# A change to a kernel

A Trainium2 kernel in raw Bass. Each change is traced through the code before it is run; then its result is given, and at the end why.

## The inputs

From the reference program:

~~~python
D_MODEL = 1024
BATCH = 1
SEQ = 512
DEPTH = 2
DEC_BATCH = 8
DEC_SEQ = 1
PAST_LEN = 4096
PAGE_SIZE = 128
N_MIXERS = 2
N_S5 = (DEPTH + 1) // 2
N_HG = DEPTH // 2
S5_GROUP = 16
S5_GROUPS = D_MODEL // S5_GROUP
S5_STATE = 64
S5_DT_MIN = 0.001
S5_DT_MAX = 0.1
HG_DK = 128
HG_HEADS = D_MODEL // HG_DK
HG_DV = D_MODEL // HG_HEADS
HG_WIDTH = HG_HEADS * HG_DK
HG_CHUNK = 64
N_MEM = 256
MEM_HEADS = 4
MEM_HD = D_MODEL // MEM_HEADS
FFN_DIM = 2816
EPS = 1e-6
kernel_name = "hybrid_s5_hgrn2_macaron_memxattn_step"
~~~

The reference program's inputs, by name, type and shape:

~~~text
x_prompt: float32 [1, 512, 1024]
x_sample: float32 [8, 1, 1024]
mem_prompt: float32 [1, 256, 1024]
state_s5_re: float32 [1, 8, 64, 64]
state_s5_im: float32 [1, 8, 64, 64]
state_hgrn: float32 [1, 8, 8, 128, 128]
cache_mem_k: float32 [2, 8, 256, 4, 256]
cache_mem_v: float32 [2, 8, 256, 4, 256]
ffn1_norm: float32 [2, 1024]
ffn1_w_in: float32 [2, 1024, 5632]
ffn1_w_out: float32 [2, 2816, 1024]
mix_norm: float32 [2, 1024]
xattn_norm: float32 [2, 1024]
mem_norm: float32 [2, 1024]
xattn_w_q: float32 [2, 1024, 1024]
xattn_w_kv: float32 [2, 1024, 2048]
xattn_w_o: float32 [2, 1024, 1024]
ffn2_norm: float32 [2, 1024]
ffn2_w_in: float32 [2, 1024, 5632]
ffn2_w_out: float32 [2, 2816, 1024]
s5_a_re: float32 [1, 64, 64]
s5_a_im: float32 [1, 64, 64]
s5_log_dt: float32 [1, 64]
s5_b_re: float32 [1, 64, 64, 16]
s5_b_im: float32 [1, 64, 64, 16]
s5_c_re: float32 [1, 64, 16, 64]
s5_c_im: float32 [1, 64, 16, 64]
s5_d: float32 [1, 64, 16]
s5_w_glu: float32 [1, 1024, 2048]
hg_w_in: float32 [1, 1024, 4096]
hg_lb_logits: float32 [2, 1024]
hg_norm: float32 [1, 128]
hg_w_out: float32 [1, 1024, 1024]
final_norm: float32 [1024]
~~~

## The kernel

This version passes the check below. Parts that the changes do not touch are left out, as marked.

~~~python
import math
import numpy as np
import concourse.bass as bass
from concourse import mybir
F32 = mybir.dt.float32
F32R = mybir.dt.float32r
I32 = mybir.dt.int32
ALU = mybir.AluOpType
ACT = mybir.ActivationFunctionType
AX = mybir.AxisListType
P = 128
D = 1024
KD = D // P
SEQ = 512
NS = 8
NT = SEQ + NS
HT = NT // 2
DEPTH = 2
FFN = 2816
FH = FFN // P // 2
# ... lines 21 to 24 left out
NJ = SG // 2
# ... lines 26 to 29 left out
HH = 8
HC = 64
NHC = SEQ // HC
LEVELS = (32, 16, 8)
# ... lines 34 to 38 left out
    def link(self, ins):
        ins.then_inc(self.sem, 1)
        self.n += 1
        self.eng.wait_ge(self.sem, self.off + self.n)
# ... lines 43 to 51 left out
class Groups:
# ... lines 53 to 64 left out
    def emptied_of(self, eng, what, a):
        q = self.at(what, a)
        eng.wait_ge(self.emptied[self.groups[q][2]], self.before(q + 1, self.groups[q][2]))
    def first(self, what):
        return next(q for q, g in enumerate(self.groups) if g[0] == what)
    def at(self, what, a):
        return next(q for q, g in enumerate(self.groups) if g[:2] == (what, a))
# ... lines 72 to 88 left out
def trunk_kernel(nc, i_, o_):
    ST = streams()
    first_pair, at_pair = {}, 0
    for name, layer, pairs, _ in ST:
        first_pair[name, layer] = at_pair
# ... lines 94 to 101 left out
    def at(name, shape, dtype, offset):
        return nc.alloc_sbuf_tensor_at(name, shape, dtype, offset=offset)
    base = (nc.sbuf_base + 63) // 64 * 64
    TILE = NT * 4
# ... lines 106 to 123 left out
    w_hi = at("w_hi", [P, 2, FH, P], F32R, o_wh)
    w_lo = at("w_lo", [P, 2, FH, P], F32R, o_wl)
    h_hi = at("h_hi", [P, FH, NT], F32R, o_hid)
    h_lo = at("h_lo", [P, FH, NT], F32R, o_hid + FH * TILE)
# ... lines 128 to 191 left out
    hgF = at("hgF", [P, NT], F32, c); c += TILE
    hgQ = [at(f"hgQ{e}", [P, NT], F32, c + e * TILE) for e in range(2)]; c += 2 * TILE
    hgK = [at(f"hgK{e}", [P, NT], F32, c + e * TILE) for e in range(2)]; c += 2 * TILE
# ... lines 195 to 203 left out
    chunk_start = at("chunk_start", [P, SEQ], F32, c); c += 2048
    hgS = at("hgS", [P, NT], F32, c); c += TILE
    sS = [at(f"sS{e}", [P, NS, P], F32, c + 4096 * e) for e in range(2)]; c += 8192
    assert c <= o_kv + 12288
    hS = at("hS", [P, NHC, P], F32, o_kv + 12288)
    lvl = [at(f"lvl{u}", [P, SEQ], F32, o_hid + KD * TILE + 2048 * u) for u in range(len(LEVELS))]
    assert KD * TILE + 2048 * len(LEVELS) <= FH * TILE
    hO = at("hO", [P, KD, NT], F32, o_hid + FH * TILE)
# ... lines 212 to 214 left out
    bC = at("bC", [P, SEQ], F32, c); c += 2048
    assert c <= o_hid + 2 * FH * TILE
    sRow = at("sRow", [P, 2, P], F32, o_small + 2048 + TILE)
    rT = at("rT", [P, NT // 4], F32, o_small + 2048 + 4 * TILE)
    c = o_small + 1024
    lbv = at("lbv", [P, 6, HH], F32, c); c += 192
    fS = [at(f"fS{e}", [P, NS], F32, c + 32 * e) for e in range(2)]; c += 64
    ebt = [at(f"ebt{e}", [P, NHC], F32, c + 32 * e) for e in range(2)]; c += 64
# ... lines 223 to 251 left out
    decay = at("decay", [P, NJ], F32, c); c += 128
# ... lines 253 to 273 left out
    lin = nc.alloc_psum_tensor("lin", [P, 2, 2, 512], F32)
# ... lines 275 to 289 left out
    lo_ready = sem("lo_ready")
    chunk_done = sem("chunk_done")
    used = [sem("used0"), sem("used1")]
# ... lines 293 to 298 left out
    h_hi_done = sem("h_hi_done")
    h_lo_done = sem("h_lo_done")
    dve_step, act_step, pool_step = sem("dve_step"), sem("act_step"), sem("pool_step")
    f_out = sem("f_out")
# ... lines 303 to 318 left out
    for l in range(DEPTH):
        xa.append(dict(fill=sem(f"xa_fill{l}"), void={"dve": sem(f"xa_void_dve{l}"), "act": sem(f"xa_void_act{l}")},
                       max=sem(f"xa_max{l}"), prob=sem(f"xa_prob{l}"), pv=sem(f"xa_pv{l}"), o_hi=sem(f"xa_o_hi{l}")))
    for name in ("zeros", "s_max", "s_prob", "rows", "clear"):
        xa[0][name] = xa[1][name] = sem("xa_" + name)
    keys_in = [sem(f"keys_in{q}") for q in range(12)]
# ... lines 325 to 331 stand in the diff
    in_tr, in_evac = sem("in_tr"), {"dve": sem("in_evac_dve"), "act": sem("in_evac_act")}
    squares_act = sem("squares_act")
    mem_squares, mem_root, mem_normed = sem("mem_squares"), sem("mem_root"), sem("mem_normed")
# ... lines 335 to 363 left out
    def over_pairs(eng, n, body, hook=None):
        name, layer, pairs, _ = ST[n]
        p0 = first_pair[name, layer]
# ... lines 367 to 382 left out
    def hidden_before(n):
        return sum(from_hidden(s_[0]) for s_ in ST[:n])
    def number(name, layer=0):
        return next(n for n, s_ in enumerate(ST) if s_[:2] == (name, layer))
    def gate_base(n):
        per = {"ffn1_in0": FH, "ffn1_in1": FH, "ffn2_in0": FH, "ffn2_in1": FH, "hg_in": 2 * HH}
        return sum(per.get(s_[0], 0) for s_ in ST[:n])
# ... lines 390 to 393 left out
    def wait(eng, semaphore, value):
        if isinstance(value, int) and value <= 0:
            return
        eng.wait_ge(semaphore, value)
# ... lines 398 to 422 left out
    XAG = [Groups(made, xa[l]["fill"], xa[l]["void"], banks=6) for l in range(DEPTH)]
# ... lines 424 to 428 left out
    XA_SCALE = 1.0 / math.sqrt(D // MH)
# ... lines 430 to 447 left out
    HG = Groups(made, hg["fill"], {"dve": hg["void_dve"], "act": hg["void_act"]}, banks=4)
    def hg_bank(q):
        return mis[:, q % 4, :]
    EXPS, DECAYS = 3 + len(LEVELS), 3 + len(LEVELS)
# ... lines 452 to 519 left out
    with block:
        @block.sync
        def _(sp):
# ... lines 523 to 593 left out
            def s5_loads():
                sp.wait_ge(chunk_done, 2 * first_pair["ffn1_out1", 0])
# ... lines 596 to 640 left out
            def s5_states_out():
# ... lines 642 to 646 left out
                sp.wait_ge(s5_fin, 2)
                for q, name in enumerate(("s5_re_s", "s5_im_s")):
                    rows = o_[name][0].rearrange("b (j g) p -> (b j) (g p)", g=2)
# ... lines 650 to 658 stand in the diff
                    sp.wait_ge(hg["s_out"], 16 * (h - 1))
                    sp.wait_ge(hg["fill"], HG.at("S", h - 2) + 1)
                elif h == 0:
                    sp.wait_ge(chunk_done, 2 * first_pair["hg_in", 1])
                    for e in range(2):
                        sp.wait_ge(kv_kout[e], 16 * KD // 2 * DEPTH)
                sp.dma_start(sS[h % 2][:], i_["state_hgrn"][0, :, h].rearrange("b k v -> k b v")).then_inc(rows_in[h % 2], 16)
# ... lines 666 to 694 left out
            def stream(n):
                def body(p, i, first, last):
# ... lines 697 to 700 left out
                    for j in range(2):
                        column, src = weights(n, i, j)
                        if ST[n][0] == "glu" and not (first or last):
                            if j == 0:
                                sp.wait_ge(lo_ready, 2 * p)
                        else:
                            wait(sp, lo_ready, 2 * p + j - 1)
# ... lines 708 to 713 left out
                        if first and j == 1 and ST[n][0] == "hg_out":
                            for h in range(HH - 2, HH):
                                states(h)
                            sp.wait_ge(hg["s_out"], 16 * HH)
# ... lines 718 to 745 left out
        def _(pool):
# ... lines 747 to 800 left out
            def squares(n, r):
# ... lines 802 to 906 left out
            def rotations():
                link = step.link
                both, c, s_ = wave[:, 0:2], wave[:, 0], wave[:, 1]
# ... lines 910 to 981 left out
            def hg_in():
# ... lines 983 to 1014 left out
        def _(act):
            step = Chain(act, act_step)
            def split(p, j, kt):
                if kt is None:
                    return
                act.wait_ge(raw_arrived[j], 16 * (p + 1))
                wait(act, chunk_done, 2 * p + j - 1)
                act.activation(w_hi[:, j, 0:kt, :], raw[:, j, 0:kt, :], ACT.Copy).then_inc(hi_ready, 1)
            def root(r):
                act.wait_ge(sums_done, r + 1)
                act.activation(two(t1[:]), mis[:, 0:2, 0:HT], ACT.Sqrt, bias=eps[:, 0:1],
                               scale=1.0 / D).then_inc(root_done, 1)
            def gain_hi(m, row):
                act.activation(tile(a_hi, m), tile(xT, m), ACT.Copy,
                               scale=vec[:, bass.ds(row + m, 1)]).then_inc(a_hi_done, 1)
# ... lines 1030 to 1127 left out
            def attend(layer):
                G, X = XAG[layer], xa[layer]
                for q, (what, a, owner) in enumerate(G.groups):
# ... lines 1131 to 1149 left out
                    elif what == "S":
# ... lines 1151 to 1154 left out
                        for t in range(2):
                            u = 2 * h + e
                            ins = act.activation(pP[:, u % 4, t, :], bank[:, t * NM:(t + 1) * NM], ACT.Exp,
                                                 bias=nmx[:, u, t:t + 1], scale=XA_SCALE, accum_out=den[:, u, t:t + 1])
# ... lines 1159 to 1170 left out
            def s5_sines():
                act.wait_ge(s5_phase, 1)
                act.activation(sm[:, 4, :], sm[:, 3, :], ACT.Sin).then_inc(s5_sin, 1)
                act.activation(sm[:, 5, :], sm[:, 3, :], ACT.Sin, scale=0.5).then_inc(s5_sin, 1)
            def s5():
# ... lines 1176 to 1178 left out
                act.activation(two(sqt[:]), mis[:, 0:2, 0:HT], ACT.Sqrt, bias=eps[:, 0:1],
                               scale=1.0 / D).then_inc(root_done, 1)
                kv_split(0, 1)
                act.wait_ge(s5_rot_out, 16 * 4)
                def packed(f):
# ... lines 1184 to 1187 left out
                    act.activation(sZ[:, f % 2, CS - 1, YC:UC], u32[:, f, SEQ:NT], ACT.Copy).then_inc(s5_z_act, 1)
                for kind, q in S5_ORDER:
# ... lines 1190 to 1225 left out
                    act.activation(dst, src, ACT.Copy).then_inc(s5_void["act"], 1)
                    if what == "Y":
                        for k in GELU_AFTER.get(a[0], ()):
                            G.emptied_of(act, "y", (k, 1))
# ... lines 1230 to 1232 left out
                for k in range(KD):
                    act.activation(h_hi[:, k, :], u32[:, k, :], ACT.Copy).then_inc(h_hi_done, 1)
            def hg_in():
                G, x, p0 = HG, hidden_before(number("hg_out", 1)), first_pair["hg_in", 1]
                POOLS = 2 + len(LEVELS)
                for h in range(HH + 3):
                    g, e, d, p, b = h - 1, h - 2, h - 3, p0 + 2 * h, h % 2
                    if h < HH:
                        split(p, 1, KD)
                    if 0 <= e < HH:
                        q = G.at("S", e)
                        act.wait_ge(hg["fill"], q + 1)
                        act.activation(sRow[:].rearrange("p a b -> p (a b)"), hg_bank(q)[:, 0:2 * P], ACT.Copy)\
                            .then_inc(hg["void_act"], 1)
                    if 0 <= g < HH:
                        for what, dst in (("V", vTok), ("K", kTok)):
                            q = G.at(what, g)
                            act.wait_ge(hg["fill"], q + 1)
                            act.activation(dst[:].rearrange("p a b -> p (a b)"), hg_bank(q), ACT.Copy)\
                                .then_inc(hg["void_act"], 1)
                    if h < HH:
                        if h == 0:
                            root(norm_of["hg_in", 1])
                            split(p + 1, 0, KD)
                            act.wait_ge(hg["lb"], 1)
# ... lines 1258 to 1264 stand in the diff
                        act.activation(hgK[b][:], t3[:], ACT.Sigmoid, scale=-1.0).then_inc(f_out, 1)
                    if 0 <= d < HH:
                        G.emptied_of(act, "R", (d, 1))
                        act.activation(h_hi[:, d, :], hO[:, d, :], ACT.Copy).then_inc(h_hi_done, 1)
                    if 0 <= e < HH:
                        G.emptied_of(act, "T", e)
                        G.emptied_of(act, "O", (e, 1))
                        if e:
                            act.wait_ge(hg["fill"], G.at("N", e - 1) + 1)
                        act.activation(hgS[:], hO[:, e, :], ACT.Square).then_inc(hg["squares"], 1)
# ... lines 1275 to 1280 stand in the diff
                    if 0 <= e < HH:
                        q = G.at("N", e)
                        act.wait_ge(hg["fill"], q + 1)
                        if e:
                            act.wait_ge(hg["fill"], G.at("R", (e - 1, 1)) + 1)
# ... lines 1286 to 1307 stand in the diff
                            act.activation(lvl[u][:], lvl[u][:], ACT.Exp).then_inc(hg["exps"], 1)
                        act.wait_ge(hg["decay"], DECAYS * h + 2 + len(LEVELS))
                        act.activation(dgK[:], dgQ[:], ACT.Exp, scale=-1.0)
                        act.activation(dgQ[:], dgQ[:], ACT.Exp).then_inc(hg["exps"], 1)
# ... lines 1312 to 1317 stand in the diff
                    if 0 <= g < HH:
                        for odd in range(2):
                            q = G.at("O", (g, odd))
                            act.wait_ge(hg["fill"], q + 1)
                            act.activation(hO[:, g, 0:SEQ].rearrange("p (t a c) -> p t a c", a=2, c=HC)[:, :, odd],
                                           hg_bank(q)[:, 0:SEQ // 2].rearrange("p (t c) -> p t c", c=HC), ACT.Copy)\
                                .then_inc(hg["void_act"], 1)
            def stream(n):
                name, layer, pairs, kt = ST[n]
                r, after, g0 = norm_of.get((name, layer)), gain_after.get((name, layer)), gate_base(n)
                def body(p, i, first, last):
# ... lines 1329 to 1335 stand in the diff
                            split(p + 1, 0, tiles_of(n, p, 1, last))
                        if is_in(name) and j == 0:
                            act.wait_ge(used[0], p + 1)
                            act.activation(t2[:], t1[:], ACT.Silu).then_inc(gate_out, 1)
                        elif is_in(name):
                            act.wait_ge(used[1], p + 1)
                            act.activation(tile(h_hi, i), t3[:], ACT.Copy).then_inc(h_hi_done, 1)
                        if name == "glu" and j == 0:
                            act.wait_ge(chunk_done, 2 * p + 1)
                            if not first:
                                act.wait_ge(used[1], p)
                            act.activation(two(t2[:]), lslot(0), ACT.Sigmoid).then_inc(used[0], 1)
                        if after is not None and is_out(name):
                            act.wait_ge(used[j], p + 1)
                            gain_hi(2 * i + j, NORM_ROW[after])
                        elif after is not None and j == 1:
                            if first and name == "glu":
                                act.wait_ge(s5_state_out, 16 * 6)
                            act.wait_ge(used[1], p + 1)
# ... lines 1355 to 1367 left out
        def _(dve):
            step = Chain(dve, dve_step)
            def split(p, j, kt):
                if kt is None:
                    return
                dve.wait_ge(hi_ready, 2 * p + j + 1)
                dve.tensor_tensor(w_lo[:, j, 0:kt, :], raw[:, j, 0:kt, :], w_hi[:, j, 0:kt, :].bitcast(F32),
                                  ALU.subtract).then_inc(lo_ready, 1)
            def gain_lo(m, r):
                dve.wait_ge(a_hi_done, KD * split_norms.index(r) + m + 1)
                dve.scalar_tensor_tensor(out=tile(a_lo, m), in0=tile(xT, m),
                                         scalar=vec[:, bass.ds(NORM_ROW[r] + m, 1)],
                                         in1=tile(a_hi, m).bitcast(F32), op0=ALU.mult,
                                         op1=ALU.subtract).then_inc(a_lo_done, 1)
            def reciprocal(r):
                dve.wait_ge(root_done, r + 1)
                step.link(dve.reciprocal(rstd[:], t1[:]))
            dve.wait_ge(vec_tr, 1)
            dve.tensor_copy(vec[:], lin[:, 0, 0, 0:NVEC]).then_inc(vec_done, 1)
# ... lines 1387 to 1397 left out
            def attend(layer):
                G, X, link = XAG[layer], xa[layer], step.link
                dve.wait_ge(used[1], first_pair["xo", layer])
                dve.memset(lin[:, 1, 0, 0:NM], 0.0).then_inc(X["clear"], 1)
# ... lines 1402 to 1576 left out
            def scan(half):
# ... lines 1578 to 1605 left out
                dve.nop().then_inc(s5_scanned, 1)
            def sample_states():
# ... lines 1608 to 1616 left out
                dve.nop().then_inc(s5_sampled, 1)
            def lower_bound_difference():
# ... lines 1619 to 1621 left out
                dve.tensor_tensor(lbv[:, 1], l1, lbv[:, 4], ALU.subtract).then_inc(hg["lb_diff"], 1)
            def lower_bound():
# ... lines 1624 to 1629 left out
                dve.nop().then_inc(hg["lb"], 1)
            def hg_in():
                G, link, x, p0 = HG, step.link, hidden_before(number("hg_out", 1)), first_pair["hg_in", 1]
# ... lines 1633 to 1635 left out
                def causal(g, u):
                    q = G.at("A", (g, u))
                    dve.wait_ge(hg["fill"], q + 1)
                    if u:
                        dve.wait_ge(hg["void_dve"], G.before(q, "dve"))
# ... lines 1641 to 1645 left out
                        dst, m = halves(attn[:], level), halves(m, level)
                        m = m.to_broadcast([P, 4, HC // (2 * level), level])
                        src = hg_bank(q)[:, 0:2 * HC].rearrange("p (q b t) -> p q b t", q=4, t=level)
                    dve.copy_predicated(dst, m, src).then_inc(hg["void_dve"], 1)
                for h in range(HH + 3):
                    g, e, d, p, b = h - 1, h - 2, h - 3, p0 + 2 * h, h % 2
                    if h < HH:
                        split(p, 1, KD)
                    if 0 <= d < HH:
                        for half in range(2):
                            q, cols = G.at("R", (d, half)), slice(half * HT, (half + 1) * HT)
                            dve.wait_ge(hg["fill"], q + 1)
                            dve.tensor_tensor(hO[:, d, cols], hO[:, d, cols], hg_bank(q)[:, 0:HT], ALU.mult)\
                                .then_inc(hg["void_dve"], 1)
                    if h < HH:
                        if h == 0:
                            reciprocal(norm_of["hg_in", 1])
                            split(p + 1, 0, KD)
                        dve.wait_ge(chunk_done, 2 * p + 1)
                        wait(dve, f_out, h)
                        dve.tensor_tensor(two(t3[:]), lslot(0), two(rstd[:]), ALU.mult).then_inc(used[0], 1)
                    if 0 <= g < HH:
                        if g:
                            dve.wait_ge(hg["fill"], G.at("O", (g - 1, 1)) + 1)
# ... lines 1670 to 1673 left out
                    if 0 <= e < HH:
                        q = G.at("T", e)
                        dve.wait_ge(hg["fill"], q + 1)
                        dve.tensor_copy(hO[:, e, SEQ:NT], hg_bank(q)[:, 0:NS]).then_inc(hg["void_dve"], 1)
                    if 0 <= e < HH:
                        dve.wait_ge(hg["squares"], e + 1)
                        link(dve.scalar_tensor_tensor(out=hO[:, e, :], in0=hgG[e % 2][:], scalar=vec[:, V_HG:V_HG + 1],
                                                      in1=hO[:, e, :], op0=ALU.mult, op1=ALU.mult))
# ... lines 1682 to 1687 stand in the diff
                            dve.wait_ge(hg["s_decay"], 2 * (h - 1))
                        dve.tensor_tensor(two(hgQ[b][:]), lslot(1), two(rstd[:]), ALU.mult).then_inc(used[1], 1)
                        dve.wait_ge(f_out, h + 1)
                        dve.tensor_scalar(fS[b][:], hgF[:, SEQ:NT], lbv[:, 5, h:h + 1], lbv[:, 4, h:h + 1],
                                          ALU.mult, ALU.add)
                        dve.wait_ge(gate_out, g0 + 2 * h + 1)
# ... lines 1694 to 1714 stand in the diff
                            dve.tensor_tensor(w[:, :, 1], c[:, :, 1], edge, ALU.subtract)
                            dve.tensor_tensor(w[:, :, 0], edge, c[:, :, 0], ALU.subtract).then_inc(hg["decay"], 1)
                        c, w = (t.rearrange("p (b t) -> p b t", t=8) for t in (bC[:], dgQ[:]))
                        dve.tensor_tensor(w, c, c[:, :, 3:4].to_broadcast([P, SEQ // 8, 8]), ALU.subtract)\
                            .then_inc(hg["decay"], 1)
# ... lines 1720 to 1725 stand in the diff
                        dve.wait_ge(hg["fill"], G.at("D", (g, 1)) + 1)
                        for n in range(NHC):
                            add = hg_bank(G.at("D", (g, n % 2)))[:, (n // 2) * P:(n // 2 + 1) * P]
                            if n == 0:
                                link(dve.tensor_copy(hS[:, 0], add))
# ... lines 1731 to 1740 stand in the diff
                            dve.wait_ge(hg["s_decay"], 2 * g + f + 1)
                            dve.wait_ge(hg["fill"], q + 1)
                            for u in range(4):
                                s_ = 4 * f + u
                                ins = dve.scalar_tensor_tensor(
# ... lines 1746 to 1756 stand in the diff
                        dve.tensor_tensor(dgK[:], dgK[:], hgK[b][:, 0:SEQ], ALU.mult).then_inc(hg["scaled_dve"], 1)
                        dve.wait_ge(chunk_done, 2 * p + 4)
                        dve.tensor_tensor(two(hgG[b][:]), lslot(1), two(rstd[:]), ALU.mult).then_inc(used[1], 1)
                        dve.wait_ge(gate_out, g0 + 2 * h + 2)
                        dve.tensor_tensor(hgG[b][:], hgG[b][:], t2[:], ALU.mult).then_inc(gated, 1)
            def stream(n):
                name, layer, pairs, kt = ST[n]
                r, after, g0 = norm_of.get((name, layer)), gain_after.get((name, layer)), gate_base(n)
                h0 = hidden_before(n)
                def hidden_lo(i):
                    dve.wait_ge(h_hi_done, h0 + i + 1)
                    dve.tensor_tensor(tile(h_lo, i), t3[:], tile(h_hi, i).bitcast(F32), ALU.subtract)\
                        .then_inc(h_lo_done, 1)
                def body(p, i, first, last):
                    inner = not (first or last or unrolled(n))
# ... lines 1772 to 1778 stand in the diff
                            split(p + 1, 0, tiles_of(n, p, 1, last))
                        if name == "glu" and j == 0:
                            continue
                        dve.wait_ge(chunk_done, 2 * p + j + 1)
                        m = 2 * i + j
                        if is_in(name) and j == 0:
                            wait(dve, gate_out, g0 + i)
                            dve.tensor_tensor(two(t1[:]), lslot(0), two(rstd[:]), ALU.mult).then_inc(used[0], 1)
                            if not first:
                                hidden_lo(i - 1)
                        elif is_in(name):
                            step.link(dve.tensor_tensor(two(t4[:]), lslot(1), two(rstd[:]), ALU.mult))
                            dve.wait_ge(gate_out, g0 + i + 1)
                            dve.tensor_tensor(t3[:], t4[:], t2[:], ALU.mult).then_inc(used[1], 1)
                            if last:
                                hidden_lo(i)
                        elif name == "glu":
                            dve.wait_ge(used[0], p + 1)
                            step.link(dve.tensor_tensor(two(t3[:]), lslot(1), two(t2[:]), ALU.mult))
                            dve.tensor_tensor(tile(xT, i), tile(xT, i), t3[:], ALU.add).then_inc(used[1], 1)
# ... lines 1799 to 1802 left out
                        elif name == "xq":
                            dve.tensor_tensor(twotile(qT, m), lslot(j), two(rstd[:]), ALU.mult).then_inc(used[j], 1)
                        else:
                            scale = 0.5 if name[:3] == "ffn" else 1.0
                            dve.scalar_tensor_tensor(out=twotile(xT, m), in0=lslot(j), scalar=scale,
                                                     in1=twotile(xT, m), op0=ALU.mult, op1=ALU.add)\
                                .then_inc(used[j], 1)
# ... lines 1810 to 1836 left out
        def _(pe):
            pe.wait_ge(consts_done, 4)
            pe.wait_ge(vrows_loaded, 16 * 9)
            pe.transpose(lin[:, 0, 0, 0:P], vrows[:], ident[:]).then_inc(vec_tr, 1)
            for t in range(4):
                pe.wait_ge(rows_in[t], 16)
# ... lines 1843 to 2011 left out
            def s5():
# ... lines 2013 to 2018 left out
                for kind, q in S5_ORDER:
# ... lines 2020 to 2090 left out
                    elif what == "y":
                        f, e = a
                        if e == 0:
                            for g in range(2):
                                G.emptied_of(pe, "Y", (f, g))
# ... lines 2096 to 2100 left out
            def hg_group(what, a):
                G = HG
                q = G.at(what, a)
# ... lines 2104 to 2110 stand in the diff
                                        hgQ[a % 2][:, SEQ + b:SEQ + b + 1].to_broadcast([P, 32]), sS[a % 2][:, b, :],
                                        start=True, stop=True)
                elif what == "T":
                    G.emptied_of(pe, "S", a)
                    for f in range(2):
                        ins = pe.matmul(bank[:, 4 * f:4 * (f + 1)], sRow[:, f, :], ident[:, 0:P:32], start=True, stop=True)
                elif what == "V" or what == "K":
                    if what == "K":
                        pe.wait_ge(hg["scaled_pool"], (2 + len(LEVELS)) * a + 1 + len(LEVELS))
                    else:
                        pe.wait_ge(used[0], first_pair["hg_in", 1] + 2 * a + 2)
# ... lines 2122 to 2124 left out
                elif what == "A":
# ... lines 2126 to 2128 left out
                    else:
                        pe.wait_ge(hg["scaled_dve"], h + 1)
# ... lines 2131 to 2145 left out
                else:
                    pe.wait_ge(hg["squares"], a + 1)
# ... lines 2148 to 2150 left out
                ins.then_inc(hg["fill"], 1)
            def hg_increments(h):
# ... lines 2153 to 2157 left out
                for t in range(4):
                    for odd in range(2):
# ... lines 2160 to 2162 left out
                        if t == 3:
                            ins.then_inc(hg["fill"], 1)
            def hg_outputs(h):
                G, e = HG, h % 2
# ... lines 2167 to 2169 left out
                G.emptied_of(pe, "A", (h, len(LEVELS)))
                G.emptied_of(pe, "V", h)
                for n in range(NHC):
# ... lines 2173 to 2179 stand in the diff
                    for v in range(2):
                        values = slice(HC * v, HC * (v + 1))
                        ins = pe.matmul(hg_bank(q + n % 2)[values, t * HC:(t + 1) * HC], hS[:, n - 1, values],
                                        inQ[e][:, n * HC:(n + 1) * HC], start=False, stop=True, skip_group_check=True)
                    if n >= NHC - 2:
                        ins.then_inc(hg["fill"], 1)
            def hg_roots(h):
                G = HG
# ... lines 2188 to 2190 left out
                pe.wait_ge(hg["inverse"], h + 1)
                for f in range(2):
                    for half in range(2):
                        c, rows = 2 * half + f, slice(HC * half, HC * (half + 1))
                        ins = pe.matmul(hg_bank(q + half)[:, f * NT // 4:(f + 1) * NT // 4],
                                        ident[rows, 32 * c:32 * c + 1].to_broadcast([HC, P]), rT[rows, :],
                                        start=True, stop=True)
# ... lines 2198 to 2204 stand in the diff
                    if h < HH:
# ... lines 2206 to 2211 stand in the diff
                        hg_group("V", g)
                        hg_group("K", g)
                        for u in range(len(LEVELS)):
                            hg_group("A", (g, u))
                    if older:
# ... lines 2217 to 2222 stand in the diff
                        hg_group("N", e)
                    if h < HH:
                        chunk(p + 1, 0, False)
                    if mine:
                        hg_increments(g)
                        hg_group("B", (g, 0))
                        hg_group("B", (g, 1))
                    if h < HH:
                        chunk(p + 1, 1, False)
                    if mine:
# ... lines 2233 to 2238 stand in the diff
                r = norm_of.get((name, layer))
                hidden = from_hidden(name)
                x_hi, x_lo = (h_hi, h_lo) if hidden else (a_hi, a_lo)
                if hidden:
                    x_done, x0 = h_lo_done, hidden_before(n)
                else:
                    r_in = next(norm_of[k_] for k_ in reversed([s_[:2] for s_ in ST[:n + 1]]) if k_ in norm_of)
                    x_done, x0 = a_lo_done, KD * split_norms.index(r_in)
                def chunk(p, j, first):
                    pe.wait_ge(lo_ready, 2 * p + j + 1)
                    wait(pe, used[j], p)
                    for ks in (range(kt - 1), range(kt - 1, kt)) if first else (range(kt),):
                        for half in range(2):
                            cols = slice(half * HT, (half + 1) * HT)
                            for k in ks:
                                if first and half == 0:
                                    pe.wait_ge(x_done, x0 + k + 1)
                                for u, (w, x) in enumerate(((w_hi, x_hi), (w_hi, x_lo), (w_lo, x_hi))):
                                    ins = pe.matmul(lin[:, j, half, 0:HT], w[:, j, k, :], x[:, k, cols],
                                                    start=k == 0 and u == 0, stop=k == kt - 1 and u == 2)
                    ins.then_inc(chunk_done, 1)
                    if first and r == 0:
                        first_sums()
# ... lines 2262 to 2267 stand in the diff
                    hg_in(chunk)
                else:
                    over_pairs(pe, n, body, hook)
# ... lines 2271 to 2277 left out
            for q in range(10):
                t, half = q // 2, q % 2
                wait(pe, y_evac, q - 1)
# ... lines 2281 to 2299 left out
    arrays, ins, outs = {}, {}, {}
# ... lines 2301 to 2303 left out
        ins[name] = nc.dram_tensor(f"in_{name}_dram", a.shape, _mybir.dt.from_np(a.dtype), kind="ExternalInput").ap()
# ... lines 2305 to 2309 left out
~~~

## The check

Each version is built for the chip and then run in the instruction-level simulator with its race detector on. The run must end, and the outputs must be finite and agree with the reference within bounds. A version can fail by a data race, a semaphore race, a deadlock, NaN or inf, wrong values, a read of memory that it has not written, or a refusal by the build. The simulator fills memory that was never written with NaN and refuses most reads of bytes that still belong to an earlier tile. The race detector takes semaphore waits and drains, with what follows from them, as order. Queue order serves between TensorE's matmuls and transposes, except in the row-tile case below; on another engine it does not order a compute instruction's write after an earlier compute instruction's read, whatever the distance. It also counts as data races, when nothing orders them, two engines on one PSUM bank and 32-partition quadrant, reads included; two matmuls from different row tiles of one tiling mode into one bank and quadrant; and two Pool instructions in which different Q7 cores both read or both write the same 16 partitions, the cores being counted from each operand's start partition. A wait on an engine's compute instruction covers its earlier compute instructions. Most reads of SBUF or PSUM bytes last written under another tensor's name are refused, padding included.

## Change 1, to the kernel above

~~~diff
--- before.py
+++ after.py
@@ -325,7 +325,7 @@
     values_in = [sem(f"values_in{q}") for q in range(7)]
     hg = {name: sem("hg_" + name) for name in
           ("fill", "void_dve", "void_act", "lb_diff", "lb_exp", "lb", "consts", "log", "decay", "exps", "scaled_pool",
-           "scaled_dve", "state", "state_out", "s_decay", "s_state", "s_out", "squares", "inverse")}
+           "scaled_dve", "state_out", "s_decay", "s_out", "squares", "inverse")}
     rows_in = [sem(f"rows_in{b}") for b in range(NS)]
     consts_done = sem("consts_done")
     vec_tr, vec_done = sem("vec_tr"), sem("vec_done")
@@ -650,9 +650,9 @@
                     for e in range(2):
                         sp.dma_start(rows[e * P:(e + 1) * P, :], hrow[:, q, e, :]).then_inc(s5_state_out, 16)
             def states(h):
-                sp.wait_ge(hg["state"], h + 1)
+                HG.emptied_of(sp, "D", (h, 1))
                 sp.dma_start(o_["hg_p"][0, 0, h], hS[:, NHC - 1, :]).then_inc(hg["state_out"], 16)
-                sp.wait_ge(hg["s_state"], 2 * (h + 1))
+                HG.emptied_of(sp, "B", (h, 1))
                 sp.dma_start(o_["hg_s"][0, :, h].rearrange("b k v -> k b v"), sS[h % 2][:]).then_inc(hg["s_out"], 16)
             def sample_states_in(h):
                 if h >= 2:
@@ -1258,7 +1258,7 @@
                         act.wait_ge(used[0], p + 1)
                         wait(act, gated, 2 * h)
                         if h >= 2:
-                            act.wait_ge(hg["s_state"], 2 * (h - 1))
+                            G.emptied_of(act, "B", (h - 2, 1))
                             act.wait_ge(hg["scaled_pool"], POOLS * (h - 1))
                             act.wait_ge(hg["scaled_dve"], h - 1)
                         act.activation(hgF[:], t3[:], ACT.Sigmoid)
@@ -1275,6 +1275,11 @@
                     if h < HH:
                         if h:
                             split(p + 1, 0, KD)
+                        act.wait_ge(f_out, h + 1)
+                        act.activation(hgK[b][:], hgK[b][:], ACT.Copy, scale=lbv[:, 5, h:h + 1])
+                        wait(act, hg["decay"], DECAYS * h)
+                        act.activation(bC[:], hgF[:, 0:SEQ], ACT.Ln, bias=lbv[:, 4, h:h + 1],
+                                       scale=lbv[:, 5, h:h + 1]).then_inc(hg["log"], 1)
                         act.wait_ge(used[1], p + 1)
                         act.activation(t2[:], hgQ[b][:], ACT.Sigmoid).then_inc(gate_out, 1)
                         split(p + 1, 1, KD)
@@ -1286,22 +1291,9 @@
                         act.activation(rT[:], hg_bank(q)[:, 0:NT // 4], ACT.Sqrt, bias=eps[:, 0:1], scale=1.0 / P)\
                             .then_inc(hg["void_act"], 1)
                     if h < HH:
-                        act.wait_ge(f_out, h + 1)
-                        act.activation(hgK[b][:], hgK[b][:], ACT.Copy, scale=lbv[:, 5, h:h + 1])
-                        wait(act, hg["decay"], DECAYS * h)
-                        act.activation(bC[:], hgF[:, 0:SEQ], ACT.Ln, bias=lbv[:, 4, h:h + 1],
-                                       scale=lbv[:, 5, h:h + 1]).then_inc(hg["log"], 1)
-                    if 0 <= g < HH:
-                        act.wait_ge(rows_in[g % 2], 16 * (1 + g // 2 + 1))
-                        for s_ in range(NS):
-                            ins = act.activation(sS[g % 2][:, s_], sS[g % 2][:, s_], ACT.Copy, scale=fS[g % 2][:, s_:s_ + 1])
-                            if s_ % 4 == 3:
-                                ins.then_inc(hg["s_decay"], 1)
-                    if h < HH:
-                        split(p + 2, 0, KD)
                         act.wait_ge(hg["decay"], DECAYS * h + 1)
                         if h >= 2:
-                            act.wait_ge(hg["state"], h - 1)
+                            G.emptied_of(act, "D", (h - 2, 1))
                         act.activation(ebt[b][:], bC[:].rearrange("p (n t) -> p n t", t=HC)[:, :, HC - 1], ACT.Exp)
                         for u in range(len(LEVELS)):
                             act.wait_ge(hg["decay"], DECAYS * h + 2 + u)
@@ -1312,6 +1304,17 @@
                         act.wait_ge(hg["decay"], DECAYS * (h + 1))
                         act.activation(outK[:], outK[:], ACT.Exp).then_inc(hg["exps"], 1)
                         act.activation(inQ[b][:], bC[:], ACT.Exp).then_inc(hg["exps"], 1)
+                    if 0 <= g < HH:
+                        act.wait_ge(rows_in[g % 2], 16 * (1 + g // 2 + 1))
+                        for s_ in range(NS):
+                            ins = act.activation(sS[g % 2][:, s_], sS[g % 2][:, s_], ACT.Copy, scale=fS[g % 2][:, s_:s_ + 1])
+                            if s_ % 4 == 3:
+                                ins.then_inc(hg["s_decay"], 1)
+                    if h < HH:
+                        split(p + 2, 0, KD)
+                    if h == HH:
+                        split(p, 1, KD)
+                    if h < HH:
                         act.wait_ge(used[1], p + 2)
                         act.wait_ge(gated, 2 * h + 1)
                         act.activation(t2[:], hgG[b][:], ACT.Sigmoid).then_inc(gate_out, 1)
@@ -1329,7 +1332,7 @@
                     for j in range(2):
                         if name == "glu" and first and j == 0:
                             act.wait_ge(kv_mm, KV)
-                        if j == 0 or not first or r is None:
+                        if (j == 0 or not first or r is None) and not (name == "hg_out" and first and j == 0):
                             split(p + j, 1 - j, tiles_of(n, p, j, last))
                         if j == 0 and first and r is not None:
                             root(r)
@@ -1682,6 +1685,12 @@
                     if h < HH:
                         if h:
                             split(p + 1, 0, KD)
+                        dve.wait_ge(hg["log"], h + 1)
+                        if h:
+                            dve.wait_ge(hg["fill"], G.at("K", g) + 1)
+                        link(dve.tensor_scalar(bC[:], bC[:], -20.0, None, ALU.max))
+                        link(dve.tensor_tensor_scan(bC[:], chunk_start[:], bC[:], 0.0, ALU.mult, ALU.add))
+                        dve.nop().then_inc(hg["decay"], 1)
                         dve.wait_ge(chunk_done, 2 * p + 2)
                         if h >= 2:
                             dve.wait_ge(hg["scaled_pool"], POOLS * (h - 1))
@@ -1694,21 +1703,7 @@
                         dve.tensor_tensor(hgQ[b][:], hgQ[b][:], t2[:], ALU.mult).then_inc(gated, 1)
                     if 0 <= g < HH:
                         causal(g, len(LEVELS))
-                    if 0 <= e < HH:
-                        G.emptied_of(dve, "N", e)
-                        dve.reciprocal(rT[:], rT[:]).then_inc(hg["inverse"], 1)
-                    if 0 <= d < HH:
-                        dve.wait_ge(h_hi_done, x + d + 1)
-                        dve.tensor_tensor(h_lo[:, d, :], hO[:, d, :], h_hi[:, d, :].bitcast(F32), ALU.subtract)\
-                            .then_inc(h_lo_done, 1)
                     if h < HH:
-                        split(p + 1, 1, KD)
-                        dve.wait_ge(hg["log"], h + 1)
-                        if h:
-                            dve.wait_ge(hg["fill"], G.at("K", g) + 1)
-                        link(dve.tensor_scalar(bC[:], bC[:], -20.0, None, ALU.max))
-                        link(dve.tensor_tensor_scan(bC[:], chunk_start[:], bC[:], 0.0, ALU.mult, ALU.add))
-                        dve.nop().then_inc(hg["decay"], 1)
                         for u, level in enumerate(LEVELS):
                             c, w = (t.rearrange("p (b a t) -> p b a t", a=2, t=level) for t in (bC[:], lvl[u][:]))
                             edge = c[:, :, 0, level - 1:level].to_broadcast([P, SEQ // (2 * level), level])
@@ -1720,6 +1715,15 @@
                         c, w = (t.rearrange("p (b t) -> p b t", t=HC) for t in (bC[:], outK[:]))
                         dve.tensor_tensor(w, c[:, :, HC - 1:HC].to_broadcast([P, NHC, HC]), c, ALU.subtract)\
                             .then_inc(hg["decay"], 1)
+                        split(p + 1, 1, KD)
+                    if 0 <= e < HH:
+                        G.emptied_of(dve, "N", e)
+                        dve.reciprocal(rT[:], rT[:]).then_inc(hg["inverse"], 1)
+                    if 0 <= d < HH:
+                        dve.wait_ge(h_hi_done, x + d + 1)
+                        dve.tensor_tensor(h_lo[:, d, :], hO[:, d, :], h_hi[:, d, :].bitcast(F32), ALU.subtract)\
+                            .then_inc(h_lo_done, 1)
+                    if h < HH:
                         dve.wait_ge(chunk_done, 2 * p + 3)
                         dve.tensor_tensor(two(hgV[b][:]), lslot(0), two(rstd[:]), ALU.mult).then_inc(used[0], 1)
                     if 0 <= g < HH:
@@ -1731,10 +1735,11 @@
                                 continue
                             if n == NHC - 1 and g:
                                 dve.wait_ge(hg["state_out"], 16 * g)
-                            link(dve.scalar_tensor_tensor(out=hS[:, n], in0=hS[:, n - 1], scalar=ebt[g % 2][:, n:n + 1],
-                                                          in1=add, op0=ALU.mult, op1=ALU.add))
-                        dve.nop().then_inc(hg["state"], 1)
-                        dve.nop().then_inc(hg["void_dve"], 2)
+                            ins = dve.scalar_tensor_tensor(out=hS[:, n], in0=hS[:, n - 1], scalar=ebt[g % 2][:, n:n + 1],
+                                                           in1=add, op0=ALU.mult, op1=ALU.add)
+                            if n < NHC - 1:
+                                link(ins)
+                        ins.then_inc(hg["void_dve"], 2)
                     if 0 <= g < HH:
                         for f in range(2):
                             q = G.at("B", (g, f))
@@ -1746,11 +1751,11 @@
                                     out=sS[g % 2][:, s_], in0=hg_bank(q)[:, u * P:(u + 1) * P],
                                     scalar=hgK[g % 2][:, SEQ + s_:SEQ + s_ + 1], in1=sS[g % 2][:, s_],
                                     op0=ALU.mult, op1=ALU.add)
-                            link(ins)
-                            dve.nop().then_inc(hg["void_dve"], 1)
-                            dve.nop().then_inc(hg["s_state"], 1)
+                            ins.then_inc(hg["void_dve"], 1)
                     if h < HH:
                         split(p + 2, 0, KD)
+                    if h == HH:
+                        split(p, 1, KD)
                     if h < HH:
                         dve.wait_ge(hg["exps"], EXPS * h + 1 + len(LEVELS))
                         dve.tensor_tensor(dgQ[:], dgQ[:], hgQ[b][:, 0:SEQ], ALU.mult)
@@ -1772,7 +1777,7 @@
                     if inner:
                         step.loop(i, 1, 1 if is_in(name) or name == "glu" else 0)
                     for j in range(2):
-                        if j == 0 or not first or r is None:
+                        if (j == 0 or not first or r is None) and not (name == "hg_out" and first and j == 0):
                             split(p + j, 1 - j, tiles_of(n, p, j, last))
                         if j == 0 and first and r is not None:
                             reciprocal(r)
@@ -2104,7 +2109,7 @@
                 G.reuse(pe, q)
                 bank = hg_bank(q)
                 if what == "S":
-                    pe.wait_ge(hg["s_state"], 2 * (a + 1))
+                    G.emptied_of(pe, "B", (a, 1))
                     for b in range(NS):
                         group = slice(32 * (b % 4), 32 * (b % 4 + 1))
                         ins = pe.matmul(bank[group, (b // 4) * P:(b // 4 + 1) * P],
@@ -2173,7 +2178,7 @@
                     rows, t = slice(HC * (n % 2), HC * (n % 2 + 1)), n // 2
                     pe.matmul(hg_bank(q + n % 2)[:, t * HC:(t + 1) * HC], vTok[rows, t, :], attn[rows, t, :],
                               start=n < 2, stop=False, skip_group_check=True)
-                pe.wait_ge(hg["state"], h + 1)
+                G.emptied_of(pe, "D", (h, 1))
                 pe.wait_ge(hg["scaled_pool"], (2 + len(LEVELS)) * (h + 1))
                 for n in range(1, NHC):
                     t = n // 2
@@ -2198,7 +2203,22 @@
                         if f == 1:
                             ins.then_inc(hg["fill"], 1)
             def hg_in(chunk):
-                p0 = first_pair["hg_in", 1]
+                p0, x0 = first_pair["hg_in", 1], hidden_before(number("hg_out", 1))
+                def projected(tiles, chunks=range(2)):
+                    p = first_pair["hg_out", 1]
+                    for j in chunks:
+                        if tiles[0] == 0:
+                            pe.wait_ge(lo_ready, 2 * p + j + 1)
+                            wait(pe, used[j], p)
+                        for half in range(2):
+                            for k in tiles:
+                                if half == 0:
+                                    pe.wait_ge(h_lo_done, x0 + k + 1)
+                                for u, (w, x) in enumerate(((w_hi, h_hi), (w_hi, h_lo), (w_lo, h_hi))):
+                                    ins = pe.matmul(lin[:, j, half, 0:HT], w[:, j, k, :], x[:, k, half * HT:(half + 1) * HT],
+                                                    start=k == 0 and u == 0, stop=k == KD - 1 and u == 2)
+                        if tiles[-1] == KD - 1:
+                            ins.then_inc(chunk_done, 1)
                 for h in range(HH + 2):
                     g, e, p = h - 1, h - 2, p0 + 2 * h
                     mine, older = 0 <= g < HH, 0 <= e < HH
@@ -2206,6 +2226,8 @@
                         chunk(p, 0, h == 0)
                     if h == 0:
                         pe.wait_ge(kv_ev2, KV * DEPTH)
+                    if h == HH:
+                        projected(range(5), range(1))
                     if older:
                         hg_group("S", e)
                     if mine:
@@ -2217,6 +2239,8 @@
                         hg_group("T", e)
                     if h < HH:
                         chunk(p, 1, False)
+                    if h == HH:
+                        projected(range(5), range(1, 2))
                     if mine:
                         hg_group("A", (g, len(LEVELS)))
                     if older:
@@ -2233,6 +2257,9 @@
                         hg_outputs(g)
                     if older:
                         hg_roots(e)
+                    if h == HH:
+                        projected(range(5, 6))
+                projected(range(6, KD))
                 HG.all_emptied(pe, len(HG.groups))
             def stream(n):
                 name, layer, pairs, kt = ST[n]
@@ -2262,6 +2289,8 @@
                     elif first and r is not None:
                         sums(r)
                 def body(p, i, first, last):
+                    if name == "hg_out" and first:
+                        return
                     for j in range(2):
                         chunk(p, j, first and j == 0)
                 if name == "hg_in":
~~~

### Trace

1. The diff, in order.
 - Semaphores `hg["state"]` and `hg["s_state"]` are dropped.
 - `states(h)` on the sync queue waits `emptied_of` D and B.
 - ACT waits B `(h-2,1)` before it overwrites `hgF` and `hgK[b]`.
 - ACT scales `hgK[b]` and writes Ln into `bC` before the Q gate.
 - ACT waits D `(h-2,1)` before `ebt`. The `sS` decay and `split(p+2,0)` move after the exps, and `split(p,1)` is added at `h == HH`.
 - ACT `stream` skips that split for hg_out's first pair at j=0.
 - DVE runs clamp and scan on `bC` before the Q chunk, and the level differences before `rT` and `h_lo`.
 - DVE's last `hS` write and the `sS` updates increment `void_dve` directly. `split(p,1)` at `h == HH` is added after them, and `stream` skips likewise.
 - PE waits `emptied_of` in S and outputs. It gains `projected`, which writes `lin[:, j]` from `w_hi`, `w_lo`, `h_hi`, `h_lo`, and its hg_out body returns on the first pair.

2. Do the replaced state waits count right? DVE empties, per trip, R(d) twice, A(g,0..2), T(e), A(g,3), D by 2, B by 1 and 1. PE fills in the order A(g,0..2), T, A(g,3), D, B, and R(e) is emptied on the next trip. `before(q + 1, owner)` for D(h,1) is therefore reached by the +2 on the n=7 instruction, and for B(h,1) by the second `ins.then_inc`. A wait on an engine's compute instruction covers its earlier compute instructions, so `hS` and `sS` are complete for PE and for the output DMA. The waits hold the same data as before.

3. Does the lost link on n=7 expose `hS[:, 6]`, which that instruction reads? The next write of it is at n=6 of the following trip, after several `link` waits on later DVE instructions. Those cover the n=7 instruction. The next write of `hS[:, 7]` also waits `hg["state_out"]`. Closed. The `sS` slots of f=0 and f=1 are disjoint, and slot g%2 returns only after S, the output DMA and a reload.

4. Is `bC` overwritten too early by the moved Ln? Its readers in trip h-1 are the DVE differences and ACT's own exps. `wait(act, hg["decay"], DECAYS * h)` covers the six DVE increments of trip h-1. ACT's self-wait `act.wait_ge(f_out, h + 1)` covers its earlier `ebt` and `inQ` reads. `hgF` is held by `gated` 2h. Closed.

5. Do the new waits close a cycle in a middle trip, h=3? DVE waits `log` 4. ACT gives it after squares(1), whose T and O groups are emptied earlier, and after `decay` 18 from trip 2. DVE then waits K(2), which `causal(2,0)` has already passed, since A(2,0) follows K(2) on PE. ACT then waits `used[1]`, which DVE gives after its scan. ACT waits N(1), which PE reaches after chunk(p,1) and A(2,3), both fed by already finished work. DVE's differences no longer wait for N, and ACT's exps follow them. The `sS` decay follows the exps, and DVE reaches B after that. No cycle here.

6. Last projection trip, h=7: let q0 = p0+16, hg_out's first pair. DVE's splits in a trip are (p,1), (p+1,0), (p+1,1), (p+2,0). With p = p0+14 the last one is split(q0,0). `lo_ready` increments once per split, so it ends at 2·q0+1.

7. Trip h=8 on PE: p = q0, g=7, e=6. `projected(range(5), range(1))` waits `lo_ready` 2·q0+1, which is met. It waits `h_lo_done` up to x0+5. DVE finished d=0..4 through trip 7, so this is met too. S(6), V(7), K(7), A(7,0..2) and T(6) follow.

8. Next on PE is `projected(range(5), range(1, 2))`. Here j=1 and `tiles[0] == 0`, so it executes `pe.wait_ge(lo_ready, 2 * p + j + 1)`, that is 2·q0+2. Who gives that increment? It is split(q0,1) on DVE. At h=8 the top `if h < HH: split(p, 1, KD)` is skipped, and so is every other `h < HH` split. The only one left is the added `if h == HH: split(p, 1, KD)`, placed after the D and B blocks.

9. What does DVE pass before that split? `causal(7, 3)` executes `dve.wait_ge(hg["fill"], q + 1)` with q the index of A(7,3). On PE, `hg_group("A", (g, len(LEVELS)))` stands directly after the `projected` call of step 8. DVE would further need N(6), D(7,1) and B(7,f), all later still on PE. So PE waits for `lo_ready` from DVE's split, and DVE waits for `fill` of A(7,3) from PE. Can another source raise `fill` or `lo_ready`? `fill` comes from PE group completions, which are stuck behind the wait. `lo_ready` appears as an increment only in DVE's `split`.

10. Does ACT offer an escape? Its split(q0,1) gives `hi_ready`, and it too stands after `act.wait_ge(hg["fill"], q + 1)` for N(6), which PE issues after A(7,3). ACT is stuck as well, so `hi_ready` for that split never comes. The cycle is double. It needs no timing: every engine runs its stream in program order up to the wait.

11. Remaining places: `projected(range(5, 6))` and `projected(range(6, KD))` keep j=0 and j=1 in separate `lin` banks, and the start flag falls only at k=0. Their accumulation is sound but is never completed. The hg_out skips match the splits moved into `hg_in`. Where the sync queue puts the raw load relative to `states` lies in left-out lines, and it does not alter the cycle.

12. Forecast: the replaced waits and the moved `bC` work close. The stop at h=8 is certain on every schedule: PE waits for `lo_ready` 2·q0+2 ahead of A(7,3), while DVE's split(q0,1) lies behind A(7,3). The run should end in a deadlock, with no earlier fault found on the printed lines.

Verdict before the run: it deadlocks (chance of passing: 4 in 100).

### Result

The version deadlocked.

~~~text
DeadlockException: Deadlock detected!
simulate(): machine quiescent with 6 timeline(s) still parked — deadlock:
  Core 0: PE waits for DVE, DVE waits for PE.
  The program has branches, so an instruction said to be still to come may never run.
  Core 0: PE is stuck at I-22977 (EventSemaphore, just before kernel.py:2218): lo_ready (Sem106) is 245 and must be >= 246. DVE I-8588 (TensorTensor, kernel.py:1377) would add 1, but comes 23 instructions after I-8552, where DVE is stuck; 40 more instructions would add to it.
  Core 0: DVE is stuck at I-8552 (EventSemaphore, just before kernel.py:1652): hg_fill (Sem195) is 121 and must be >= 122. PE I-23021 (Matmult, kernel.py:2144) would add 1, but comes 39 instructions after I-22977, where PE is stuck; 14 more instructions would add to it.
  Core 0: ACT is stuck at I-5280 (EventSemaphore, just before kernel.py:1291): hg_fill (Sem195) is 121 and must be >= 123. PE I-23021 (Matmult, kernel.py:2144) would add 1, but comes 39 instructions after I-22977, where PE is stuck; 14 more instructions would add to it.
  Core 0: SP is stuck at I-1217 (DMACopy, kernel.py:654): hg_void_dve (Sem196) is 78 and must be >= 81. DVE I-8553 (CopyPredicated, kernel.py:1652) would add 1, but comes 1 instruction after I-8552, where DVE is stuck; 8 more instructions would add to it.
  Core 0: PL is stuck at I-2827 (TensorTensor, kernel.py:811): used0 (Sem108) is 122 and must be >= 123. DVE I-8609 (TensorScalarPtr, kernel.py:1812) would add 1, but comes 34 instructions after I-8552, where DVE is stuck; 20 more instructions would add to it.
~~~

## Trying a fix

Steps 8 to 10 found it: PE waits `lo_ready` 246 (2·122+2) ahead of A(7,3), whose `fill` 122 DVE needs; ACT needs 123 for N(6). The `range(1, 2)` call must follow B(7,1), since both splits stand behind N(6) and DVE's behind D and B.

~~~diff
--- before.py
+++ after.py
@@ -2240,6 +2240,4 @@
                     if h < HH:
                         chunk(p, 1, False)
-                    if h == HH:
-                        projected(range(5), range(1, 2))
                     if mine:
                         hg_group("A", (g, len(LEVELS)))
@@ -2252,4 +2250,6 @@
                         hg_group("B", (g, 0))
                         hg_group("B", (g, 1))
+                    if h == HH:
+                        projected(range(5), range(1, 2))
                     if h < HH:
                         chunk(p + 1, 1, False)
~~~

A(7,3), N(6), D and B(7,1) are now issued before the wait, so ACT and DVE can reach both splits and SP can finish `states(7)`. Tiles 0 to 4 of j=1 still precede tile 5, so start flags and `chunk_done` order stay. The remaining risk is a fault after the old stop: the left-out lines of SP's raw load and of Pool, or a race in the moved `bC` work. Both look sound from the printed lines. Chance of passing: 85 in 100.

The patched version passed the check.

The run confirms that the cycle is gone and that no later fault fails the check; the patched version was not run on a chip. The patch cures the fault. It gives up the place of the j=1 matmuls on tiles 0 to 4 between T(6) and A(7,3). "must follow B(7,1)" holds only while the splits stay put: putting both splits of trip 8 ahead of the waits for A(7,3) and N(6) could be another place to mend. That rests on left-out lines: ACT's split waits `raw_arrived`, and if SP's load stands behind `states(7)`, it needs B(7,1) all the same.

## Why change 1 failed

The deciding rule comes from the code: a wait holds all later work of its engine, and each increment stands behind the other's wait. Before the change, the matmuls of hg_out's first pair and its split for j=1 stood in `stream`. PE had issued every HG group before those matmuls, so no group waited behind them. A chip would hang too (not run); the Trainium skill's page Debugging Trainium Hangs names unsatisfiable semaphore waits as a cause.

The trace in hindsight. The forecast was right, by the real cause. Steps 8 and 9 decided it and hold, and step 10 holds for ACT. SP's 78 against 81 fits the count in step 2: one for A(7,3) and two for D.

Step 5 places `causal(2,0)` ahead of the K wait, which rests on left-out lines; the run got past those trips. Step 11 left the load order on SP open. The pass of the patched version shows that no second cycle comes from it there.

To carry over. When matmuls of the next stream are hoisted into the tail of a loop, check for each hoisted wait that the load and the splits which feed it stand on SP, on ACT and on DVE before any wait for groups that PE issues after it, in the extra trip h == HH above all.
